# A change to a kernel

A Trainium2 kernel in Tile. Each change is traced through the code before it is run; then its result is given, and at the end why.

## The inputs

From the reference program:

~~~python
D_MODEL = 1024
BATCH = 1
SEQ = 256
DEPTH = 2
DEC_BATCH = 8
DEC_SEQ = 16
PAST_LEN = 512
CHUNK = 64
N_HEADS = 8
N_KV_HEADS = 2
HEAD_DIM = 64
GQA_GROUP = N_HEADS // N_KV_HEADS
ROT_DIM = HEAD_DIM // 4
ROPE_THETA = 500000.0
WINDOW = 128
WIN_CHUNKS = WINDOW // CHUNK
SSM_HEADS = 16
SSM_HEAD_DIM = 64
SSM_INNER = SSM_HEADS * SSM_HEAD_DIM
SSM_GROUPS = 2
SSM_STATE = 128
SSM_CHUNK = 64
CONV_WIDTH = 4
CONV_DIM = SSM_INNER + 2 * SSM_GROUPS * SSM_STATE
GM_WIDTH = 512
GM_GROUPS = 4
GM_GROUP_DIM = GM_WIDTH // GM_GROUPS
GM_CHUNK = 128
D_FF = 4 * D_MODEL
N_BRANCH = 3
Q_W = N_HEADS * HEAD_DIM
KV_W = N_KV_HEADS * HEAD_DIM
N_IN = Q_W + 2 * KV_W + SSM_INNER + CONV_DIM + SSM_HEADS + 2 * GM_WIDTH + N_BRANCH * D_MODEL
EPS = 1e-6
kernel_name = 'hybrid_streaming_encoder_step'
~~~

The reference program's inputs, by name, type and shape:

~~~text
x_prompt: float32 [1, 256, 1024]
x_sample: float32 [8, 16, 1024]
c_prompt: float32 [1, 1024]
c_sample: float32 [8, 1024]
cache_attn_k: float32 [2, 8, 128, 2, 64]
cache_attn_v: float32 [2, 8, 128, 2, 64]
state_ssm: float32 [2, 8, 16, 64, 128]
state_conv: float32 [2, 8, 3, 1536]
w_ada: float32 [2, 1024, 6144]
b_ada: float32 [2, 6144]
g_mix: float32 [2, 1024]
w_in: float32 [2, 1024, 7440]
sinks: float32 [2, 8]
conv_w: float32 [2, 4, 1536]
conv_b: float32 [2, 1536]
dt_bias: float32 [2, 16]
a_log: float32 [2, 16]
d_skip: float32 [2, 16]
ssm_norm_w: float32 [2, 1024]
gm_ln_g: float32 [2, 512]
gm_ln_b: float32 [2, 512]
gm_w_s: float32 [2, 4, 128, 128]
gm_b_s: float32 [2, 4, 128]
w_attn_o: float32 [2, 512, 1024]
w_ssm_o: float32 [2, 1024, 1024]
w_gm_o: float32 [2, 512, 1024]
w_out: float32 [2, 1024, 1024]
g_ff: float32 [2, 1024]
w_ff1: float32 [2, 1024, 4096]
w_ff2: float32 [2, 4096, 1024]
g_final: float32 [1024]
~~~

## The kernel

This version passes the check below.

~~~python
import math
from contextlib import ExitStack
import numpy as np
import concourse.bass as bass
import concourse.tile as tile
from concourse import mybir
from concourse._compat import with_exitstack
F32 = mybir.dt.float32
F32R = mybir.dt.float32r
AF = mybir.ActivationFunctionType
ALU = mybir.AluOpType
AX = mybir.AxisListType
L = 2
D = 1024
T = 384
NC = 10
TM = T + NC
NP = 256
KD = 8
U = 1024
UKV = 544
EPS = 1e-6
GC = math.sqrt(2.0 / math.pi)
NEG = -1e30
AHEAD = 1000
SPARE = [[12 + 6 * n for n in range(12)] + [83 + a * n for n in range(b)] for a, b in ((5, 12), (7, 4))]
def _layout(*fields):
    at, out = 0, {}
    for name, width in fields:
        out[name] = (at, width)
        at += width
    return out, at
SM, SMW = _layout(
    ("b_ada", 48), ("g_mix", 8), ("g_ff", 8), ("ssm_w", 8), ("conv_w", 48), ("conv_b", 12),
    ("dskip", 8), ("sink_s", 2), ("dt_bias", 16), ("a_log", 16), ("sinks", 8),
)
CN, CNW = _layout(
    ("ident", 128), ("t1", 128), ("t1s", 128), ("s1", 128), ("s1s", 128),
    ("sel", 8), ("cos", 24), ("sin", 24),
)
GM, GMW = _layout(("ln_g", 512), ("ln_b", 512), ("bs", 512), ("wp", 512), ("ws", 512))
GROUPS, NU = _layout(
    ("gu", 4), ("gv", 4), ("q", 4), ("xbc", 12), ("gm", 12), ("attn", 12), ("z", 8), ("ssm", 16), ("out", 8), ("ff1", 32), ("ff2", 32),
)
XBC = [0, 1, 2, 3, 8, 10, 4, 5, 6, 7, 9, 11]
ADA = [(k, 8 + k) for k in range(8)] + [(k, k + 1) for k in range(16, 24, 2)] + [(24 + k, 32 + k) for k in range(8)] + [(k, k + 1) for k in range(40, 48, 2)]
@with_exitstack
def trunk_kernel(ctx, tc, x_in, c_in, w_ada, sm_in, gf_in, cn_in, wst, wkv, gmc, kc_in, vc_in, hs_in, cs_in,
                 y_out, kp_out, vp_out, sp_out, ks_out, vs_out, ss_out, co_out, gv_out):
    nc = tc.nc
    pe, act, dve, pool, sp = nc.tensor, nc.scalar, nc.vector, nc.gpsimd, nc.sync
    cpool = ctx.enter_context(tc.tile_pool(name="cpool", bufs=1))
    wpool = ctx.enter_context(tc.tile_pool(name="wpool", bufs=1))
    pspool = ctx.enter_context(tc.tile_pool(name="pspool", bufs=1, space=bass.MemoryType.PSUM))
    ids = [0]
    def nm(s):
        ids[0] += 1
        return f"{s}{ids[0]}"
    def psum(tag, bufs):
        return pspool.tile([128, 512], F32, tag=tag, name=nm(tag), bufs=bufs)
    def acc():
        return psum("acc", 3)
    def mx():
        return psum("mx", 3)
    def yi():
        return psum("yi", 1)
    def yy():
        return psum("yy", 1)
    def mm(out, lhsT, rhs, start, stop):
        pe.matmul(out, lhsT, rhs, start=start, stop=stop, skip_group_check=True)
    def one(shape, name):
        return cpool.tile(list(shape), F32, name=name)
    sc = one([128, KD, 32], "sc")
    cn = one([128, CNW], "cn")
    sm = one([128, L, SMW], "sm")
    gfin = one([128, KD], "gfin")
    x = one([128, KD, T], "x")
    ones = one([128, 128], "ones")
    s1r = cpool.tile([128, 128], F32R, name="s1r")
    eps1 = one([128, 1], "eps1")
    eps4 = one([128, 1], "eps4")
    cpad = one([128, 2, 128], "cpad")
    sp.dma_start(out=sc, in_=c_in)
    for k in range(0, KD, 2):
        sp.dma_start(out=x[:, k:k + 2, :], in_=x_in[:, k:k + 2, :])
    sp.dma_start(out=cn, in_=cn_in)
    sp.dma_start(out=sm, in_=sm_in)
    pool.memset(ones, 1.0)
    pool.memset(eps1, EPS)
    pool.memset(eps4, 4.0 * EPS)
    pool.memset(cpad, 0.0)
    def const(name):
        o, w = CN[name]
        return cn[:, o:o + w]
    ident, t1, t1s, s1, s1s, sel = (const(n) for n in ("ident", "t1", "t1s", "s1", "s1s", "sel"))
    cos, sin = (const(n).rearrange("p (i d) -> p i d", i=3) for n in ("cos", "sin"))
    def small(l, name):
        o, w = SM[name]
        return sm[:, l, o:o + w]
    def transpose(out, in_):
        pe.transpose(out, in_, ident)
    def raw_tile():
        return wpool.tile([128, U], F32, tag="raw", name=nm("raw"), bufs=4)
    def hot():
        return tc.high_priority(offset=AHEAD)
    def split(raw, n, place=None, bufs=4):
        hi = (place or wpool).tile([128, U], F32R, tag="whi", name=nm("whi"), bufs=bufs)
        lo = (place or wpool).tile([128, U], F32R, tag="wlo", name=nm("wlo"), bufs=bufs)
        with hot():
            act.copy(hi[:, :n], raw[:, :n])
            dve.tensor_tensor(lo[:, :n], raw[:, :n], hi[:, :n].bitcast(F32), ALU.subtract)
        return hi[:, :n], lo[:, :n]
    class Stream:
        def __init__(self, l):
            self.l, self.at, self.n, self.ready, self.part = l, {}, 0, [], iter(())
        def unit(self, group, *place):
            if self.ready:
                return self.ready.pop(0)
            n = self.at.get(group, 0)
            self.at[group] = n + 1
            self.n += 1
            if self.n in SPARE[self.l]:
                self.part = ada(*flow[self.l].pop(0))
            next(self.part, None)
            r = raw_tile()
            sp.dma_start(out=r[:, :U], in_=wst[self.l, GROUPS[group][0] + n])
            return split(r, U, *place)
        def fetch(self, group):
            self.ready.append(self.unit(group))
    def f_block(out, w, acts, k0, nk, nk_all):
        whi, wlo = w
        for k in range(nk):
            a, b = whi[:, k * 128:(k + 1) * 128], wlo[:, k * 128:(k + 1) * 128]
            hi, lo = acts[k0 + k]
            mm(out, a, hi, k0 + k == 0, False)
            mm(out, a, lo, False, False)
            mm(out, b, hi, False, k0 + k == nk_all - 1)
    def f_blocks(outs, ws, acts):
        for k in range(KD):
            f_chunk(outs, ws, acts, k)
    def f_chunk(outs, ws, acts, k):
        c = slice(k * 128, (k + 1) * 128)
        hi, lo = acts[k]
        for out, (whi, wlo) in zip(outs, ws):
            mm(out, whi[:, c], hi, k == 0, False)
            mm(out, wlo[:, c], hi, False, False)
        for out, (whi, wlo) in zip(outs, ws):
            mm(out, whi[:, c], lo, False, k == KD - 1)
    def t_group(outs, units, n, kper, acts):
        k = 0
        for whi, wlo in units:
            for kk in range(kper):
                a, b = whi[:, kk * n:(kk + 1) * n], wlo[:, kk * n:(kk + 1) * n]
                hi, lo = acts[k]
                for i in range(3):
                    c = slice(i * 128, (i + 1) * 128)
                    mm(outs[i][:, :n], hi[:, c], a, k == 0, False)
                    mm(outs[i][:, :n], lo[:, c], a, False, False)
                    mm(outs[i][:, :n], hi[:, c], b, False, k == KD - 1)
                k += 1
    def bc(ap, shape, axis):
        return ap.unsqueeze(axis).to_broadcast(list(shape))
    def bt(ap):
        return bc(ap, (128, 8, 16), 2)
    def smp(ap):
        return ap.rearrange("p (b t) -> p b t", b=8)
    def to_hl(hi, lo, t):
        act.copy(hi, t)
        dve.tensor_tensor(lo, t, hi.bitcast(F32), ALU.subtract)
    mod = {}
    def ada(l, a, b, raws=raw_tile, bank=acc):
        if l not in mod:
            mod[l] = cpool.tile([128, 48, NC], F32, tag="mod", name=nm("mod"), bufs=2)
        w = [raws() for _ in range(2)]
        for u in range(2):
            sp.dma_start(out=w[u][:, :U], in_=w_ada[l, ADA.index((a, b)), u])
        yield
        p = bank()
        for u in range(2):
            for k in range(4):
                mm(p[32 * k:32 * k + 32, 0:256], sc[:, 4 * u + k, :], w[u][:, k * 256:(k + 1) * 256], u == 0, u == 1)
        s = ck()[:, 0:256]
        dve.tensor_copy(s, p[:, 0:256])
        yield
        for j in range(2):
            transpose(p[:, 256 + j * 128:384 + j * 128], s[:, j * 128:(j + 1) * 128])
        t = wpool.tile([128, 2, NC], F32, tag="adar", name=nm("adar"), bufs=2)
        dve.tensor_reduce(t, p[:, 256:512].rearrange("p (c k n) -> p c n k", c=2, k=4)[:, :, 0:NC], AX.X, ALU.add)
        two = slice(a, b + 1, b - a)
        dve.tensor_tensor(mod[l][:, two, :], t, bc(small(l, "b_ada")[:, two], (128, 2, NC), 2), ALU.add)
    def finish(step):
        for _ in step:
            pass
    flow = [[(0, *p) for p in ADA[8:]] + [(1, *p) for p in ADA[:8]], [(1, *p) for p in ADA[8:]]]
    def ck():
        return wpool.tile([128, T], F32, tag="ck", name=nm("ck"), bufs=4)
    class Norm:
        def __init__(self):
            self.n, self.parts = 0, []
        def add(self, ap, last_tanh=True):
            t = wpool.tile([128, T], F32, tag="sqa", name=nm("sqa"), bufs=1) if self.n == 0 else ck()
            if self.n < KD - 1:
                act.activation(t, ap, AF.Square)
            else:
                act.activation(t[:, :NP], ap[:, :NP], AF.Square)
                pool.tensor_tensor(t[:, NP:], ap[:, NP:], ap[:, NP:], ALU.mult)
            self.n += 1
            if self.n == 6 and last_tanh:
                act.activation(wpool.tile([128, 1], F32, tag="root", name=nm("root"), bufs=1), t[:, 0:1], AF.Sqrt)
            if 1 < self.n < KD:
                dve.tensor_tensor(self.parts[0], self.parts[0], t, ALU.add)
            else:
                self.parts.append(t)
        def rstd(self, eps):
            p = mx()
            v, r = p[:, 400:403], p[:, :T]
            for j, a in enumerate(self.parts):
                for i in range(3):
                    mm(v[:, i:i + 1], a[:, i * 128:(i + 1) * 128], ones[:, 0:1], j + i == 0, j + i == 3)
            d = wpool.tile([128, 3], F32, tag="sd", name=nm("sd"), bufs=2)
            act.activation(d, v, AF.Sqrt, bias=eps, scale=1.0 / D)
            dve.reciprocal(d, d)
            g = ck()
            for i in range(3):
                c = slice(i * 128, (i + 1) * 128)
                if i == 1:
                    act.mul(g[:, c], ident, d[:, i:i + 1])
                else:
                    dve.tensor_scalar(g[:, c], ident, d[:, i:i + 1], None, ALU.mult)
                mm(r[:, c], ones, g[:, c], True, True)
            return r
    def hchunks(width=T):
        return [
            (wpool.tile([128, TM], F32R, tag="hhi", name=nm("hhi"), bufs=KD)[:, :width],
             wpool.tile([128, TM], F32R, tag="hlo", name=nm("hlo"), bufs=KD)[:, :width])
            for _ in range(KD)
        ]
    def modulated(l, k, rstd, which, gname, out, place):
        hi, lo = out
        c = which * 24 + k
        shift, scale = mod[l][:, c, :], mod[l][:, c + 8, :]
        a = wpool.tile([128, NC], F32, tag="amod", name=nm("amod"), bufs=4)
        dve.tensor_scalar(a, scale, 1.0, small(l, gname)[:, k:k + 1], ALU.add, ALU.mult)
        t = place()[:, :T]
        dve.tensor_tensor(t, x[:, k, :], rstd, ALU.mult)
        s = smp(t[:, NP:])
        pool.tensor_tensor(s, s, bt(a[:, 1:9]), ALU.mult)
        pool.tensor_tensor(s, s, bt(shift[:, 1:9]), ALU.add)
        act.activation(hi[:, :NP], t[:, :NP], AF.Identity, bias=shift[:, 0:1], scale=a[:, 0:1])
        dve.tensor_scalar(t[:, :NP], t[:, :NP], a[:, 0:1], shift[:, 0:1], ALU.mult, ALU.add)
        act.copy(hi[:, NP:], t[:, NP:])
        dve.tensor_tensor(lo, t, hi.bitcast(F32), ALU.subtract)
    class Early:
        def __init__(self, l, which, gname, acts):
            self.l, self.which, self.gname, self.acts = l, which, gname, acts
        def add(self, k):
            hi, lo = self.acts[k]
            c = self.which * 24 + k
            a = wpool.tile([128, NC], F32, tag="amod", name=nm("amod"), bufs=4)
            dve.tensor_scalar(a, mod[self.l][:, c + 8, :], 1.0, small(self.l, self.gname)[:, k:k + 1], ALU.add, ALU.mult)
            s = wpool.tile([128, 128 + NC], F32, tag="rs", name=nm("rs"), bufs=2)
            pool.tensor_tensor(smp(s[:, 0:128]), smp(x[:, k, NP:]), bt(a[:, 1:9]), ALU.mult)
            pool.tensor_copy(s[:, 128:], mod[self.l][:, c, :])
            act.activation(hi[:, :NP], x[:, k, :NP], AF.Identity, scale=a[:, 0:1])
            act.copy(hi[:, NP:], s)
            dve.scalar_tensor_tensor(lo[:, :NP], x[:, k, :NP], a[:, 0:1], hi[:, :NP].bitcast(F32), ALU.mult, ALU.subtract)
            pool.tensor_tensor(lo[:, NP:], s, hi[:, NP:].bitcast(F32), ALU.subtract)
    def settle(p, rstd):
        t = ck()
        s = wpool.tile([128, NC], F32, tag="adat", name=nm("adat"), bufs=2)
        with hot():
            act.copy(s, p[:, T:TM])
            dve.tensor_tensor(t, p[:, :T], rstd, ALU.mult)
            dve.tensor_scalar(t[:, :NP], t[:, :NP], s[:, 0:1], None, ALU.add)
            pool.tensor_tensor(smp(t[:, NP:]), smp(t[:, NP:]), bt(s[:, 1:9]), ALU.add)
        return t
    def entry(l, norm, which, early, place, group):
        ws, ps = [streams[l].unit(group) for _ in range(2)], [mx() for _ in range(2)]
        f_blocks([p[:, :TM] for p in ps], ws, early.acts)
        with tc.high_priority(offset=2 * AHEAD):
            rstd = norm.rstd(eps1)
        rs = ck()
        act.copy(rs, rstd)
        h = hchunks()
        for k in range(KD):
            with tc.high_priority(offset=2 * AHEAD):
                modulated(l, k, rstd, which, early.gname, h[k], place)
        return h, [settle(p, rs) for p in ps]
    def residual(p, k, g):
        t = wpool.tile([128, 128 + NC], F32, tag="rs", name=nm("rs"), bufs=2)[:, 0:128]
        dve.tensor_tensor(smp(t), smp(p[:, NP:T]), bt(g[:, k, 1:9]), ALU.mult)
        dve.scalar_tensor_tensor(x[:, k, :NP], p[:, :NP], g[:, k, 0:1], x[:, k, :NP], ALU.mult, ALU.add)
        dve.tensor_tensor(x[:, k, NP:], x[:, k, NP:], t, ALU.add)
    th = ck()[:, 0:256].rearrange("p (k n) -> p k n", k=KD)
    act.activation(th, sc, AF.Tanh, scale=0.5)
    dve.scalar_tensor_tensor(sc, th, 1.0, sc, ALU.add, ALU.mult)
    dve.tensor_scalar(sc, sc, 0.5, None, ALU.mult)
    streams = [Stream(l) for l in range(L)]
    with tc.tile_pool(name="start", bufs=1) as start:
        def early():
            return start.tile([128, U], F32, tag="early", name=nm("early"), bufs=14)
        norm = Norm()
        for k in range(KD):
            norm.add(x[:, k, :])
        finish(ada(0, 0, 8, early, mx))
        rstd = norm.rstd(eps1)
        h0, first, ws = hchunks(), [acc(), acc(), acc(), yy()], []
        for k in range(KD):
            if k:
                finish(ada(0, k, 8 + k, early, mx))
            modulated(0, k, rstd, 0, "g_mix", h0[k], lambda: start.tile([128, T], F32, tag="h", name=nm("h"), bufs=6))
            if k > 1 and k < 6:
                ws.append(streams[0].unit("gu", start, 4))
            if k == 5:
                for j in range(k):
                    f_chunk([p[:, :T] for p in first], ws, h0, j)
            if k > 4:
                f_chunk([p[:, :T] for p in first], ws, h0, k)
    sp.dma_start(out=gfin, in_=gf_in)
    dve.tensor_copy(s1r, s1)
    def mixers(l, pa, st, h, first):
        def tm(dt=F32):
            return pa.tile([128, 512], dt, tag="tm", name=nm("tm"), bufs=14)
        def quad(dt=F32, width=T):
            return pa.tile([128, 4, TM], dt, tag="quad", name=nm("quad"), bufs=4)[:, :, :width]
        def wide(shape):
            return pa.tile([128, *shape], F32, tag="wide", name=nm("wide"), bufs=3)
        def tiny(shape):
            return pa.tile([128, *shape], F32, tag="tiny", name=nm("tiny"), bufs=8)
        def single(shape, name, dt=F32):
            return pa.tile([128, *shape], dt, tag=name, name=nm(name), bufs=1)
        cols = [slice(i * 128, (i + 1) * 128) for i in range(3)]
        def gelu2(out, p, n):
            a = tm()[:, :n]
            with hot():
                act.activation(a, p, AF.Square)
                dve.tensor_scalar(a, a, GC * 0.044715, GC, ALU.mult, ALU.add)
                dve.tensor_tensor(a, a, p, ALU.mult)
                act.activation(a, a, AF.Tanh)
                dve.scalar_tensor_tensor(out, a, 1.0, p, ALU.add, ALU.mult)
        u = quad()
        ps = [acc() for _ in range(4 - len(first))]
        f_blocks([p[:, :T] for p in ps], [st.unit("gu") for _ in ps], h)
        for c, p in enumerate(first + ps):
            gelu2(u[:, c], p[:, :T], T)
        outs = [mx() for _ in range(3)]
        t_group(outs, [st.unit("gv") for _ in range(4)], 512, 2, h)
        gml = [tm() for _ in range(5)]
        for n, t in enumerate(gml):
            sp.dma_start(out=t, in_=gmc[l, :, n * 512:(n + 1) * 512])
        lg, lb, gbs, wp, ws = gml
        for w, mk in ((wp, t1), (ws, t1s)):
            wv = w.rearrange("p (g t) -> p g t", g=4)
            pool.tensor_tensor(wv, wv, bc(mk, (128, 4, 128), 1), ALU.mult)
        vg = []
        for i in range(3):
            v = tm()
            gelu2(v, outs[i], 512)
            st6 = tiny((6,))
            mv = tiny((2,))
            dve.bn_stats(st6, v)
            dve.bn_aggr(mv, st6)
            vg.append((v, mv))
        for v, mv in vg:
            act.activation(mv[:, 1:2], mv[:, 1:2], AF.Sqrt, bias=eps4)
            dve.reciprocal(mv[:, 1:2], mv[:, 1:2])
            dve.tensor_scalar(v, v, mv[:, 0:1], mv[:, 1:2], ALU.subtract, ALU.mult)
            pool.tensor_tensor(v, v, lg, ALU.mult)
            pool.tensor_tensor(v, v, lb, ALU.add)
        sp.dma_start(out=gv_out[l], in_=vg[2][0])
        outs = [acc() for _ in range(3)]
        units = []
        for n in range(4):
            r = raw_tile()
            sp.dma_start(out=r[:, :UKV], in_=wkv[l, n])
            units.append(split(r, UKV))
        t_group(outs, units, 272, 2, h)
        kv = single((3, 272), "kv")
        for i in range(3):
            with hot():
                act.copy(kv[:, i, :], outs[i][:, :272])
        dt, dta = single((3, 16), "dt"), single((3, 16), "dta")
        nega, raw, e, z, z2 = tiny((16,)), tiny((3, 16)), tiny((3, 16)), tiny((3, 16)), tiny((3, 16))
        act.activation(nega, small(l, "a_log"), AF.Exp)
        dve.tensor_tensor(raw, kv[:, :, 256:272], bc(small(l, "dt_bias"), (128, 3, 16), 1), ALU.add)
        dve.scalar_tensor_tensor(e, raw, -1.0, raw, ALU.mult, ALU.min)
        act.activation(e, e, AF.Exp)
        dve.tensor_scalar(z, e, 2.0, None, ALU.add)
        dve.reciprocal(z, z)
        dve.tensor_tensor(z, z, e, ALU.mult)
        dve.tensor_tensor(z2, z, z, ALU.mult)
        dve.tensor_scalar(e, z2, 1.0 / 15, None, ALU.mult)
        for n in (13, 11, 9, 7, 5, 3):
            dve.scalar_tensor_tensor(e, e, 1.0 / n, z2, ALU.add, ALU.mult)
        dve.scalar_tensor_tensor(e, e, 1.0, z, ALU.add, ALU.mult)
        dve.tensor_scalar(raw, raw, 0.0, None, ALU.max)
        dve.scalar_tensor_tensor(dt, e, 2.0, raw, ALU.mult, ALU.add)
        dve.scalar_tensor_tensor(dta, dt, -1.0, bc(nega, (128, 3, 16), 1), ALU.mult, ALU.mult)
        dtr = single((2, 3, 16), "dtr", F32R)
        to_hl(dtr[:, 0], dtr[:, 1], dta)
        dsel = single((144,), "dsel")
        dve.tensor_tensor(
            dsel[:, 0:128].rearrange("p (b h) -> p b h", b=8), bc(dta[:, 2], (128, 8, 16), 1), bc(sel, (128, 8, 16), 2), ALU.mult)
        dve.tensor_copy(dsel[:, 128:144], dta[:, 1])
        outs = [mx() for _ in range(3)]
        t_group(outs, [st.unit("q") for _ in range(4)], 512, 2, h)
        qs = [tm() for _ in range(3)]
        for i in range(3):
            with hot():
                act.mul(qs[i], outs[i], 0.125)
        def rope(src, heads, i):
            v = src.rearrange("p (h d) -> p h d", d=64)
            x1, x2 = v[:, :, 0:8], v[:, :, 8:16]
            c, s = bc(cos[:, i], (128, heads, 8), 1), bc(sin[:, i], (128, heads, 8), 1)
            t = [pa.tile([128, 8, 8], F32, tag="rt", name=nm("rt"), bufs=4) for _ in range(4)]
            for dst, a, b in zip(t, (x1, x2, x2, x1), (c, s, c, s)):
                pool.tensor_tensor(dst[:, :heads], a, b, ALU.mult)
            pool.tensor_tensor(x1, t[0][:, :heads], t[1][:, :heads], ALU.subtract)
            pool.tensor_tensor(x2, t[2][:, :heads], t[3][:, :heads], ALU.add)
        for i in range(3):
            rope(kv[:, i, 0:128], 2, i)
        for i in range(3):
            rope(qs[i], 8, i)
        for (ko, vo), i in zip(((kp_out, vp_out), (ks_out, vs_out)), (1, 2)):
            sp.dma_start(out=ko[l], in_=kv[:, i, 0:128])
            sp.dma_start(out=vo[l], in_=kv[:, i, 128:256])
        ex = single((240,), "ex")
        ecum = [ex[:, i * 16:i * 16 + 16] for i in range(3)]
        erest = [ex[:, 48 + i * 16:64 + i * 16] for i in range(3)]
        decb = ex[:, 96:224].rearrange("p (b h) -> p b h", b=8)
        etot = ex[:, 224:240]
        def sums():
            p = mx()
            two = dta[:, 0:2].rearrange("p i h -> p (i h)")
            for o, w, r in ((0, t1, two), (32, t1s, dta[:, 2]), (48, s1, two), (80, s1s, dta[:, 2]), (96, ones, dsel)):
                mm(p[:, o:o + r.shape[1]], w, r, True, True)
            act.activation(ex, p[:, 0:240], AF.Exp)
        qT = wide((4, NP))
        qTs = tm().rearrange("p (b g q) -> p b g q", b=8, g=4)
        kT = single((T,), "kT")
        def turn_k():
            p = mx()
            for i in range(3):
                transpose(p[:, cols[i]], kv[:, i, 0:128])
            act.copy(kT, p[:, :T])
        def turn_q(i):
            p = mx()
            for g in range(4):
                transpose(p[:, g * 128:(g + 1) * 128], qs[i][:, g * 128:(g + 1) * 128])
            if i < 2:
                act.copy(qT[:, :, cols[i]], p.rearrange("p (g t) -> p g t", g=4))
            else:
                act.copy(qTs.rearrange("p b g q -> p g b q"), p.rearrange("p (g b q) -> p g b q", g=4, b=8))
        ghi, glo = quad(F32R), quad(F32R)
        gm = [(ghi[:, g], glo[:, g]) for g in range(4)]
        def mix(i):
            gb = gbs.rearrange("p (g t) -> p g t", g=4)
            w = ws if i == 2 else wp
            p = mx()
            for g in range(4):
                c = slice(g * 128, (g + 1) * 128)
                mm(p[:, c], vg[i][0][:, c], w[:, c], True, True)
            t = tm()
            tv = t.rearrange("p (g t) -> p g t", g=4)
            if i < 2:
                dve.tensor_tensor(t, p, gbs, ALU.add)
            else:
                dve.tensor_tensor(
                    t.rearrange("p (g b q) -> p g b q", g=4, b=8), p.rearrange("p (g b q) -> p g b q", g=4, b=8),
                    bc(gb[:, :, 0:16], (128, 4, 8, 16), 2), ALU.add)
            dve.scalar_tensor_tensor(tv, u[:, :, cols[i]], 0.5, tv, ALU.mult, ALU.mult)
            to_hl(ghi[:, :, cols[i]], glo[:, :, cols[i]], tv)
        ahi, alo = quad(F32R), quad(F32R)
        def softmax_rows(pt, n, sink, e):
            m, den, es = tiny((4,)), tiny((4,)), tiny((4,))
            dve.tensor_reduce(m[:, :n], pt, AX.X, ALU.max)
            dve.tensor_tensor(m[:, :n], m[:, :n], sink, ALU.max)
            dve.tensor_scalar(m[:, :n], m[:, :n], -1.0, None, ALU.mult)
            dve.tensor_tensor(es[:, :n], m[:, :n], sink, ALU.add)
            act.activation(es[:, :n], es[:, :n], AF.Exp)
            for g in range(n):
                act.activation(e[:, g], pt[:, g], AF.Exp, bias=m[:, g:g + 1], accum_out=den[:, g:g + 1])
            dve.tensor_tensor(den[:, :n], den[:, :n], es[:, :n], ALU.add)
            dve.reciprocal(den[:, :n], den[:, :n])
            return den[:, :n]
        def scores(i, g0, ng, nk):
            pk = [mx().rearrange("p (g k) -> p g k", g=ng) for _ in range(2)]
            for kh in range(2):
                r = slice(64 * kh, 64 * kh + 64)
                for g in range(ng):
                    mm(pk[kh][:, g], qT[r, g0 + g, cols[i]], kT[r, 0:nk], True, True)
            es = []
            for kh in range(2):
                dve.memset(pk[kh][0:64, :, nk - 64:nk], NEG)
                if i == 1:
                    dve.memset(pk[kh][64:128, :, 0:64], NEG)
                e = tm().rearrange("p (g k) -> p g k", g=ng)
                den = softmax_rows(pk[kh], ng, small(l, "sinks")[:, kh * 4 + g0:kh * 4 + g0 + ng], e)
                pool.tensor_tensor(e, e, bc(den, (128, ng, nk), 2), ALU.mult)
                es.append(e)
            return es
        def turn_p(i, ng, es, kh):
            pts = []
            for kt in range(i + 1):
                p = mx()
                for g in range(ng):
                    transpose(p[:, g * 128:(g + 1) * 128], es[kh][:, g, kt * 128:(kt + 1) * 128])
                pt = tm()
                act.copy(pt[:, :ng * 128], p[:, :ng * 128])
                pts.append(pt)
            return pts
        def values(i, ng, po, kh, pts):
            for kt, pt in enumerate(pts):
                mm(po[64 * kh:64 * kh + 64, :ng * 128], kv[:, kt, 128 + 64 * kh:192 + 64 * kh], pt[:, :ng * 128],
                   kt == 0, kt == i)
        def attended(i, g0, ng, po):
            pv = po[:, :ng * 128].rearrange("p (g t) -> p g t", g=ng)
            act.copy(ahi[:, g0:g0 + ng, cols[i]], pv)
            dve.tensor_tensor(alo[:, g0:g0 + ng, cols[i]], pv, ahi[:, g0:g0 + ng, cols[i]].bitcast(F32), ALU.subtract)
        def attn_sample():
            kc, vc = wide((8, 144)), wide((8, 128))
            sp.dma_start(out=kc[:, :, 0:128], in_=kc_in[l])
            sp.dma_start(out=vc, in_=vc_in[l])
            pool.tensor_copy(kc[:, :, 128:144], smp(kT[:, NP:]))
            pcs, pns = [tm() for _ in range(2)], [tm() for _ in range(2)]
            for kh in range(2):
                pool.memset(pns[kh], 0.0)
            for hf in range(2):
                pk = [mx()[:, 0:288].rearrange("p (r k) -> p r k", r=2) for _ in range(2)]
                for kh in range(2):
                    w = slice(64 * kh, 64 * kh + 64)
                    for r in range(2):
                        for b2 in range(2):
                            b = (hf * 2 + r) * 2 + b2
                            mm(pk[kh][64 * b2:64 * b2 + 64, r], qTs[w, b].rearrange("p g q -> p (g q)"), kc[w, b], True, True)
                for kh in range(2):
                    e = tm()[:, 0:288].rearrange("p (r k) -> p r k", r=2)
                    den = softmax_rows(pk[kh], 2, small(l, "sink_s")[:, kh:kh + 1].to_broadcast([128, 2]), e)
                    pc = pcs[kh].rearrange("p (r k) -> p r k", r=4)[:, hf * 2:hf * 2 + 2]
                    pool.tensor_tensor(pc, e[:, :, 0:128], bc(den, (128, 2, 128), 2), ALU.mult)
                    for b2 in range(2):
                        w = slice(64 * b2, 64 * b2 + 64)
                        for r in range(2):
                            pr = hf * 2 + r
                            o = pr * 128 + (2 * pr + b2) * 16
                            dve.tensor_scalar(pns[kh][w, o:o + 16], e[w, r, 128:144], den[w, r:r + 1], None, ALU.mult)
                yield
            po = yi()
            for kh in range(2):
                w = slice(64 * kh, 64 * kh + 64)
                pts = []
                for src in (pns[kh], pcs[kh]):
                    p = mx()
                    for r in range(4):
                        transpose(p[:, r * 128:(r + 1) * 128], src[:, r * 128:(r + 1) * 128])
                    pt = tm()
                    act.copy(pt, p)
                    pts.append(pt)
                yield
                mm(po[w, :], kv[:, 2, 128 + 64 * kh:192 + 64 * kh], pts[0], True, False)
                for b in range(8):
                    c = slice(b * 64, (b + 1) * 64)
                    mm(po[w, c], vc[:, b, w], pts[1][:, c], False, True)
            pv = po.rearrange("p (b g q) -> p g b q", b=8, g=4)
            for g in range(4):
                o = smp(ahi[:, g, NP:])
                act.copy(o, pv[:, g])
                dve.tensor_tensor(smp(alo[:, g, NP:]), pv[:, g], o.bitcast(F32), ALU.subtract)
        attn = [(ahi[:, g], alo[:, g]) for g in range(4)]
        cst, cout = single((12, 8, 3), "cst"), single((12, 9, 3), "cout")
        sp.dma_start(out=cst, in_=cs_in[l])
        cwh = single((60,), "cwh")
        o = SM["conv_w"][0]
        dve.tensor_scalar(cwh, sm[:, l, o:o + 60], 0.5, None, ALU.mult)
        cw, cb = cwh[:, 0:48].rearrange("p (c i) -> p c i", c=12), cwh[:, 48:60]
        xs = {}
        def conv(c):
            side()
            p = acc()
            f_block(p[:, :T], st.unit("xbc"), h, 0, KD, KD)
            xp = tm()[:, 0:411]
            xsm = xp[:, 259:411].rearrange("p (b t) -> p b t", b=8)
            pool.memset(xp[:, 0:3], 0.0)
            pool.tensor_copy(xsm[:, :, 0:3], cst[:, c])
            with hot():
                act.copy(xp[:, 3:259], p[:, :NP])
                act.copy(xsm[:, :, 3:19], smp(p[:, NP:T]))
            pool.tensor_copy(cout[:, c, 0, :], xp[:, 256:259])
            pool.tensor_copy(cout[:, c, 1:9, :], xsm[:, :, 16:19])
            y = tm()
            n = slice(0, 408)
            act.activation(y[:, n], xp[:, n], AF.Identity, bias=cb[:, c:c + 1], scale=cw[:, c, 0:1])
            for i in range(1, 4):
                dve.scalar_tensor_tensor(y[:, n], xp[:, i:i + 408], cw[:, c, i:i + 1], y[:, n], ALU.mult, ALU.add)
            act.activation(xp[:, n], y[:, n], AF.Tanh)
            q = pa.tile([128, T], F32, tag="xs" if c < 8 else "bc", name=nm("xs"), bufs=8 if c < 8 else 4)
            dve.scalar_tensor_tensor(q[:, :NP], xp[:, :NP], 1.0, y[:, :NP], ALU.add, ALU.mult)
            ths, ys = (a[:, 259:411].rearrange("p (b t) -> p b t", b=8)[:, :, 0:16] for a in (xp, y))
            dve.scalar_tensor_tensor(smp(q[:, NP:]), ths, 1.0, ys, ALU.add, ALU.mult)
            xs[c] = q
        def heads(ap):
            return ap.rearrange("p (h d) -> p h d", h=8)
        def hb_(ap):
            return bc(ap, (128, 8, 64), 2)
        def ssd(g):
            Bf, Cf = xs[8 + g], xs[10 + g]
            hs = slice(8 * g, 8 * g + 8)
            half = slice(g * 512, (g + 1) * 512)
            bts = single((3, 128), "bts")
            p = mx()
            for i in range(3):
                transpose(p[:, cols[i]], Bf[:, cols[i]])
            act.copy(bts, p[:, :T].rearrange("p (i n) -> p i n", i=3))
            btr = single((2, 128), "btr", F32R)
            to_hl(btr[:, 0], btr[:, 1], bts[:, 2])
            for q in range(2):
                o = cpad[:, q].rearrange("p (r q t) -> p r q t", r=4, q=2)[:, :, q]
                pool.tensor_copy(o, Cf[:, NP:].rearrange("p (r q t) -> p r q t", r=4, q=2)[:, :, q])
            cbm = single((3, 128), "cbm")
            p = mx()
            for i in range(3):
                mm(p[:, cols[i]], Bf[:, cols[i]], Cf[:, cols[i]], True, True)
            dve.tensor_tensor(cbm[:, 0:2], p[:, 0:256].rearrange("p (i n) -> p i n", i=2), bc(t1, (128, 2, 128), 1), ALU.mult)
            dve.tensor_tensor(cbm[:, 2], p[:, 256:384], t1s, ALU.mult)
            xdt, xde = [], []
            def scaled(i):
                p = mx()
                for c in range(4):
                    transpose(p[:, c * 128:(c + 1) * 128], xs[4 * g + c][:, cols[i]])
                a, b = tm(), tm()
                dve.tensor_tensor(heads(a), heads(p), hb_(dt[:, i, hs]), ALU.mult)
                pool.tensor_tensor(heads(b), heads(a), hb_(erest[i][:, hs]), ALU.mult)
                xdt.append(a)
                xde.append(b)
            scaled(0)
            yield
            scaled(1)
            scaled(2)
            s0, sl = tm(), tm()
            p = mx()
            mm(p, bts[:, 0], xde[0], True, True)
            act.copy(s0, p)
            yield
            p = mx()
            mm(p, bts[:, 1], xde[1], True, True)
            pool.tensor_tensor(heads(sl), heads(s0), hb_(etot[:, hs]), ALU.mult)
            dve.tensor_tensor(sl, sl, p, ALU.add)
            sp.dma_start(out=sp_out[l, :, half], in_=sl)
            yin = {1: tm()}
            p = mx()
            mm(p, Cf[:, 128:256], s0, True, True)
            dve.tensor_tensor(heads(yin[1]), heads(p), hb_(ecum[1][:, hs]), ALU.mult)
            xr = [tm(F32R) for _ in range(2)]
            to_hl(xr[0], xr[1], xde[2])
            def decay(hq, i):
                h0 = 8 * g + 4 * hq
                rs = [tm(F32R).rearrange("p (h t) -> p h t", h=4) for _ in range(2)]
                for j, e in enumerate((pool, dve)):
                    e.tensor_tensor(
                        rs[j], bc(t1, (128, 4, 128), 1), bc(dtr[:, j, i, h0:h0 + 4].bitcast(F32), (128, 4, 128), 2), ALU.mult)
                return rs
            def mask(hq, i, rs):
                p = mx()
                for j in range(2):
                    mm(p, s1r, rs[j].rearrange("p h t -> p (h t)"), j == 0, j == 1)
                m = tm().rearrange("p (h t) -> p h t", h=4)
                act.activation(m, p.rearrange("p (h t) -> p h t", h=4), AF.Exp)
                dve.tensor_tensor(m, m, bc(cbm[:, i], (128, 4, 128), 1), ALU.mult)
                return m
            def within(hq, i, m):
                p = yy()
                yb = [p[:, c * 128:(c + 1) * 128] for c in range(2)]
                for c in range(2):
                    for hh in range(2):
                        o = (4 * hq + 2 * c + hh) * 64
                        mm(yb[c][64 * hh:64 * hh + 64], xdt[i][:, o:o + 64], m[:, 2 * c + hh], c == 0, i == 0)
                if i:
                    for c in range(2):
                        o = (2 * hq + c) * 128
                        mm(yb[c], yin[i][:, o:o + 128], ident, False, True)
                for c in range(2):
                    k = 4 * g + 2 * hq + c
                    y = xs[k][:, cols[i]]
                    dve.scalar_tensor_tensor(y, y, small(l, "dskip")[:, k:k + 1], yb[c], ALU.mult, ALU.add)
            py = yi()
            def sample(n, b, hb):
                r = slice(32 * (b // 2), 32 * (b // 2) + 32)
                hn = tm()
                mm(py[r, :], cpad[:, b % 2, r], hb, n < 4, n >= 4)
                bm = pa.tile([128, 2, 128], F32R, tag="bm", name=nm("bm"), bufs=2)
                dve.tensor_scalar(bm, btr.bitcast(F32), sel[:, b:b + 1], None, ALU.mult)
                p = mx()
                mm(p, bm[:, 0], xr[0], True, False)
                mm(p, bm[:, 0], xr[1], False, False)
                mm(p, bm[:, 1], xr[0], False, True)
                pool.tensor_tensor(heads(hn), heads(hb), hb_(decb[:, b, hs]), ALU.mult)
                dve.tensor_tensor(hn, hn, p, ALU.add)
                sp.dma_start(out=ss_out[l, :, b, half], in_=hn)
            def state(b):
                hb = tm()
                sp.dma_start(out=hb, in_=hs_in[l, :, b, half])
                return hb
            todo = [(0, 0), (1, 0), (0, 1), (1, 1), (0, 2), (1, 2)]
            order = (0, 2, 4, 6, 1, 3, 5, 7)
            hb, rs, m = state(order[0]), decay(*todo[0]), None
            yield
            for n, b in enumerate(order):
                if n < 7:
                    nxt = state(order[n + 1])
                if m is not None:
                    within(*todo[n - 1], m)
                    m = None
                if n < 4:
                    m = mask(*todo[n], rs)
                    if n < 3:
                        rs = decay(*todo[n + 1])
                sample(n, b, hb)
                hb = nxt
                yield
            yin[2] = tm()
            dve.tensor_tensor(heads(yin[2]), heads(py), hb_(ecum[2][:, hs]), ALU.mult)
            ms = [mask(*a, decay(*a)) for a in todo[4:]]
            yield
            for a, m in zip(todo[4:], ms):
                within(*a, m)
        def chores():
            yield
            sums()
            turn_k()
            mix(0)
            yield
            turn_q(0)
            mix(1)
            yield
            a = (0, 0, 4, 128)
            es = scores(*a)
            turn_q(1)
            mix(2)
            yield
            pts = [turn_p(0, 4, es, kh)for kh in range(2)]
            turn_q(2)
            yield
            po = yi()
            for kh in range(2):
                values(0, 4, po, kh, pts[kh])
            attended(0, 0, 4, po)
            for g0 in (0, 2):
                es = scores(1, g0, 2, 256)
                yield
                po = yi()
                pts = turn_p(1, 2, es, 0)
                yield
                values(1, 2, po, 0, pts)
                pts = turn_p(1, 2, es, 1)
                yield
                values(1, 2, po, 1, pts)
                attended(1, g0, 2, po)
            yield from attn_sample()
            yield from ssd(0)
            yield from ssd(1)
        work = chores()
        def side():
            next(work, None)
        for c in XBC:
            conv(c)
        sp.dma_start(out=co_out[l], in_=cout)
        mgt = [wide((3, T)) for _ in range(3)]
        mg = [mgt[k // 3][:, k % 3] for k in range(KD)]
        def gate(group):
            side()
            p = acc()
            f_block(p[:, :T], st.unit(group), h, 0, KD, KD)
            t = ck()
            with hot():
                act.activation(t, p[:, :T], AF.Tanh, scale=0.5)
            return t
        def half_branch(group, acts, first):
            for n in range(0, KD, 2):
                gs = [gate(group), gate(group)]
                side()
                whi, wlo = st.unit(group)
                for j in range(2):
                    p = acc()
                    f_block(p[:, :T], (whi[:, j * 512:(j + 1) * 512], wlo[:, j * 512:(j + 1) * 512]), acts, 0, 4, 4)
                    o = mg[n + j] if first else gs[j]
                    with hot():
                        dve.scalar_tensor_tensor(o, gs[j], 1.0, p[:, :T], ALU.add, ALU.mult)
                    if not first:
                        pool.tensor_tensor(mg[n + j], mg[n + j], o, ALU.add)
        half_branch("gm", gm, True)
        half_branch("attn", attn, False)
        sq = Norm()
        sh, sl = [quad(F32R), quad(F32R)], [quad(F32R), quad(F32R)]
        ssm = [(sh[c // 4][:, c % 4], sl[c // 4][:, c % 4]) for c in range(KD)]
        for c in range(KD):
            side()
            p = acc()
            f_block(p[:, :T], st.unit("z"), h, 0, KD, KD)
            t = ck()
            with hot():
                act.activation(t, p[:, :T], AF.Tanh, scale=0.5)
                dve.scalar_tensor_tensor(t, t, 1.0, p[:, :T], ALU.add, ALU.mult)
            if c == 4:
                for _ in work:
                    pass
            dve.tensor_tensor(xs[c], xs[c], t, ALU.mult)
            sq.add(xs[c], False)
            w = small(l, "ssm_w")[:, c:c + 1]
            act.mul(ssm[c][0], xs[c], w)
            dve.scalar_tensor_tensor(ssm[c][1], xs[c], w, ssm[c][0].bitcast(F32), ALU.mult, ALU.subtract)
        rs = tm()[:, :T]
        act.copy(rs, sq.rstd(eps4))
        gs = [gate("ssm") for _ in range(2)]
        m2 = hchunks()
        for n in range(KD):
            g = gs.pop(0)
            p = acc()
            f_block(p[:, :T], st.unit("ssm"), ssm, 0, KD, KD)
            if n < KD - 2:
                gs.append(gate("ssm"))
            with hot():
                dve.scalar_tensor_tensor(g, g, 1.0, p[:, :T], ALU.add, ALU.mult)
            pool.tensor_tensor(g, g, rs, ALU.mult)
            dve.tensor_tensor(mg[n], mg[n], g, ALU.add)
            to_hl(m2[n][0], m2[n][1], mg[n])
        gh = cpool.tile([128, KD, NC], F32, tag="gh", name=nm("gh"), bufs=1)
        dve.tensor_scalar(gh, mod[l][:, 16:24, :], 0.5, None, ALU.mult)
        norm = Norm()
        xh, xl = [[quad(F32R, TM) for _ in range(2)] for _ in range(2)]
        early = Early(l, 1, "g_ff", [(xh[k // 4][:, k % 4], xl[k // 4][:, k % 4]) for k in range(KD)])
        for n in range(KD):
            p = acc()
            f_block(p[:, :T], st.unit("out"), m2, 0, KD, KD)
            residual(p, n, gh)
            norm.add(x[:, n, :])
            early.add(n)
        return norm, early
    def mlp(l, pb, st, h, first):
        f = []
        ps = [acc() for _ in range(2)]
        f_blocks([p[:, :T] for p in ps], [st.unit("ff1") for _ in ps], h)
        ps = first + ps
        for n in range(32):
            if n < 4:
                p = ps[n]
            else:
                p = acc()
                f_block(p[:, :T], st.unit("ff1"), h, 0, KD, KD)
            t = ck()
            act.activation(t, p[:, :T], AF.Relu)
            dve.tensor_tensor(t, t, t, ALU.mult)
            hi = pb.tile([128, T], F32R, tag="fhi", name=nm("fhi"), bufs=32)
            lo = pb.tile([128, T], F32R, tag="flo", name=nm("flo"), bufs=32)
            to_hl(hi, lo, t)
            f.append((hi, lo))
        norm = Norm()
        early = Early(1, 0, "g_mix", hchunks(TM)) if not l else None
        for n in range(KD):
            p = acc()
            for q in range(4):
                f_block(p[:, :T], st.unit("ff2"), f, q * 8, 8, 32)
            residual(p, n, mod[l][:, 40:48, :])
            norm.add(x[:, n, :])
            if not l:
                early.add(n)
        return norm, early
    for l in range(L):
        with tc.tile_pool(name=f"pa{l}", bufs=1, reuse_waits="tile") as pa:
            if l:
                h0, first = entry(l, norm, 0, early, lambda: pa.tile([128, 512], F32, tag="tm", name=nm("tm"), bufs=14), "gu")
            norm, early = mixers(l, pa, streams[l], h0, first)
        with tc.tile_pool(name=f"pb{l}", bufs=1, reuse_waits="tile") as pb:
            h, first = entry(l, norm, 1, early, ck, "ff1")
            norm, early = mlp(l, pb, streams[l], h, first)
    rstd = norm.rstd(eps1)
    for k in range(KD):
        dve.scalar_tensor_tensor(x[:, k, :], x[:, k, :], gfin[:, k:k + 1], rstd, ALU.mult, ALU.mult)
        sp.dma_start(out=y_out[:, k, :], in_=x[:, k, :])
def _blocks(w):
    l, k, n = w.shape
    return w.reshape(l, k // 128, 128, n // 128, 128).transpose(0, 3, 2, 1, 4).reshape(l, n // 128, 128, k)
def _rows(w, per):
    l, k, n = w.shape
    return w.reshape(l, k // 128 // per, per, 128, n).transpose(0, 1, 3, 2, 4).reshape(l, k // 128 // per, 128, per * n)
def _pairs(w):
    b = _blocks(w)
    l, n, p, k = b.shape
    return b.reshape(l, n // 2, 2, p, k).transpose(0, 1, 3, 2, 4).reshape(l, n // 2, p, 2 * k)
def _host(i):
    f = np.float32
    ins = {k: np.asarray(v) for k, v in i.items()}
    xa = np.concatenate([ins["x_prompt"][0], ins["x_sample"].reshape(128, D)])
    o = {"x": xa.T.reshape(KD, 128, T).transpose(1, 0, 2)}
    c = np.zeros((D, 32), f)
    c[:, 0] = ins["c_prompt"][0]
    c[:, 1:9] = ins["c_sample"].T
    o["c"] = c.reshape(KD, 128, 32).transpose(1, 0, 2)
    wa = ins["w_ada"].reshape(L, 2, 4, 128, 48, 128)
    o["w_ada"] = np.stack([wa[:, :, :, :, list(p)].transpose(0, 1, 3, 2, 4, 5).reshape(L, 2, 128, U) for p in ADA], axis=1)
    def cols(v):
        return v.reshape(L, -1, 128).transpose(0, 2, 1)
    def rep(v):
        return np.broadcast_to(v[:, None, :], (L, 128, v.shape[-1]))
    sinks = ins["sinks"]
    srow = np.arange(128) % 64 // 16
    s = {
        "b_ada": cols(ins["b_ada"]), "g_mix": cols(ins["g_mix"]), "g_ff": cols(ins["g_ff"]), "ssm_w": cols(ins["ssm_norm_w"]),
        "conv_w": ins["conv_w"].reshape(L, 4, 12, 128).transpose(0, 3, 2, 1).reshape(L, 128, 48),
        "conv_b": cols(ins["conv_b"]), "dskip": cols(np.repeat(ins["d_skip"], 64, axis=1)),
        "sink_s": np.stack([sinks[:, k * 4 + srow] for k in range(2)], axis=2),
        "dt_bias": rep(ins["dt_bias"]), "a_log": rep(ins["a_log"]), "sinks": rep(sinks),
    }
    o["sm"] = np.concatenate([s[n] for n in SM], axis=2).transpose(1, 0, 2)
    o["gf"] = ins["g_final"].reshape(KD, 128).T
    a = np.arange(128)
    same = a[:, None] // 16 == a[None, :] // 16
    le, gt = a[:, None] <= a[None, :], a[:, None] > a[None, :]
    pos = np.stack([a, a + 128, 512 + a % 16], axis=1).astype(f)
    inv = (f(500000.0) ** (-np.arange(8, dtype=f) * f(2.0 / 16))).astype(f)
    ang = (pos[:, :, None] * inv).astype(f).astype(np.float64)
    k = {
        "ident": np.eye(128), "t1": le, "t1s": le & same, "s1": gt, "s1s": gt & same,
        "sel": a[:, None] // 16 == np.arange(8),
        "cos": np.cos(ang).reshape(128, 24), "sin": np.sin(ang).reshape(128, 24),
    }
    o["cn"] = np.concatenate([k[n].astype(f) for n in CN], axis=1)
    w = ins["w_in"]
    q = w[:, :, 0:512].reshape(L, D, 2, 4, 64).transpose(0, 1, 3, 2, 4).reshape(L, D, 512)
    o["wkv"] = _rows(np.concatenate([w[:, :, 512:768], w[:, :, 3328:3344]], axis=2), 2)
    xbc = _blocks(w[:, :, 1792:3328])[:, XBC]
    gates = _blocks(w[:, :, 4368:7440])
    wo = ins["w_attn_o"].reshape(L, 2, 4, 64, D).transpose(0, 2, 1, 3, 4).reshape(L, 512, D)
    ao, go, so = _pairs(wo), _pairs(ins["w_gm_o"]), _blocks(ins["w_ssm_o"])
    def half(g, b):
        out = []
        for n in range(4):
            out += [g[:, 2 * n], g[:, 2 * n + 1], b[:, n]]
        return np.stack(out, axis=1)
    gs = gates[:, 8:16]
    ss = np.stack([gs[:, 0], gs[:, 1]] + [a[:, n] for k in range(6) for a, n in ((so, k), (gs, k + 2))] + [so[:, 6], so[:, 7]], axis=1)
    ff2 = ins["w_ff2"].reshape(L, 4, 8, 128, 8, 128).transpose(0, 4, 1, 3, 2, 5).reshape(L, 32, 128, U)
    g = {
        "gu": _blocks(w[:, :, 3344:3856]), "gv": _rows(w[:, :, 3856:4368], 2), "q": _rows(q, 2), "xbc": xbc,
        "gm": half(gates[:, 16:24], go), "attn": half(gates[:, 0:8], ao), "z": _blocks(w[:, :, 768:1792]), "ssm": ss,
        "out": _blocks(ins["w_out"]), "ff1": _blocks(ins["w_ff1"]), "ff2": ff2,
    }
    o["wst"] = np.concatenate([g[n] for n in GROUPS], axis=1)
    gw = ins["gm_w_s"]
    wp = gw.transpose(0, 3, 1, 2).reshape(L, 128, 512)
    wsm = np.zeros((L, 128, 4, 128), f)
    for b in range(8):
        r = slice(b * 16, b * 16 + 16)
        wsm[:, r, :, r] = gw[:, :, 0:16, 0:16].transpose(0, 3, 1, 2)
    o["gmc"] = np.concatenate([rep(ins["gm_ln_g"]), rep(ins["gm_ln_b"]), rep(ins["gm_b_s"].reshape(L, 512)), wp, wsm.reshape(L, 128, 512)], axis=2)
    o["kc"] = ins["cache_attn_k"].reshape(L, 8, 128, 128).transpose(0, 3, 1, 2)
    o["vc"] = ins["cache_attn_v"].reshape(L, 8, 128, 128).transpose(0, 2, 1, 3)
    o["hs"] = ins["state_ssm"].reshape(L, 8, 1024, 128).transpose(0, 3, 1, 2)
    o["cs"] = ins["state_conv"].reshape(L, 8, 3, 12, 128).transpose(0, 4, 3, 1, 2)
    return o
_INS = ["x", "c", "w_ada", "sm", "gf", "cn", "wst", "wkv", "gmc", "kc", "vc", "hs", "cs"]
_OUTS = [
    ("y", (128, KD, T)), ("kp", (L, 128, 128)), ("vp", (L, 128, 128)), ("sp", (L, 128, 1024)),
    ("ks", (L, 128, 128)), ("vs", (L, 128, 128)), ("ss", (L, 128, 8, 1024)), ("co", (L, 128, 12, 9, 3)), ("gv", (L, 128, 512)),
]
def kernel(**inputs):
    import concourse.bacc as _bacc
    from concourse.bass_utils import run_bass_kernel_spmd as _run
    nc = _bacc.Bacc("TRN2", target_bir_lowering=False, num_devices=1)
    host = _host(inputs)
    arrays, args = {}, []
    for name in _INS:
        a = np.ascontiguousarray(host[name])
        arrays[f"in_{name}_dram"] = a
        args.append(nc.dram_tensor(f"in_{name}_dram", a.shape, F32, kind="ExternalInput").ap())
    for name, shape in _OUTS:
        args.append(nc.dram_tensor(f"out_{name}_dram", shape, F32, kind="ExternalOutput").ap())
    with tile.TileContext(nc) as tc:
        trunk_kernel(tc, *args)
    r = _run(nc, [arrays], core_ids=[0])
    g = {name: np.asarray(r.results[0][f"out_{name}_dram"]) for name, _ in _OUTS}
    y = g["y"].transpose(2, 1, 0).reshape(T, D)
    sp = g["sp"].transpose(0, 2, 1).reshape(L, 1, 16, 64, 128)
    ss = g["ss"].transpose(0, 2, 3, 1).reshape(L, 8, 16, 64, 128)
    co = g["co"].transpose(0, 3, 4, 2, 1).reshape(L, 9, 3, 1536)
    kv = [g[n].reshape(L, 1, 128, 2, 64) for n in ("kp", "vp")]
    ks = [g[n].reshape(L, 8, 16, 2, 64) for n in ("ks", "vs")]
    out = (
        y[:NP].reshape(1, NP, D), y[NP:].reshape(8, 16, D), kv[0], kv[1], sp, co[:, 0:1],
        ks[0], ks[1], ss, co[:, 1:9], g["gv"].reshape(L, 8, 16, 512),
    )
    return tuple(np.ascontiguousarray(v) for v in out)
~~~

## The check

Each version is built for the chip and then run in the instruction-level simulator with its race detector on. The run must end, and the outputs must be finite and agree with the reference within bounds. A version can fail by a data race, a semaphore race, a deadlock, NaN or inf, wrong values, a read of memory that it has not written, or a refusal by the build. The simulator fills memory that was never written with NaN and refuses most reads of bytes that still belong to an earlier tile. Tile gives a tile its slot at its first write; tiles of one tag take their slots in the order in which the code first writes them, while other ready work may be reordered; a deadlock over slots is found when the kernel is built.

## Change 1, to the kernel above

~~~diff
--- before.py
+++ after.py
@@ -275,17 +275,27 @@
             pool.tensor_tensor(smp(t[:, NP:]), smp(t[:, NP:]), bt(s[:, 1:9]), ALU.add)
         return t
     def entry(l, norm, which, early, place, group):
-        ws, ps = [streams[l].unit(group) for _ in range(2)], [mx() for _ in range(2)]
-        f_blocks([p[:, :TM] for p in ps], ws, early.acts)
+        ps = [yi(), yy(), mx(), mx()]
+        outs = [p[:, :TM] for p in ps]
+        f_blocks(outs[:2], [streams[l].unit(group) for _ in range(2)], early.acts)
         with tc.high_priority(offset=2 * AHEAD):
             rstd = norm.rstd(eps1)
-        rs = ck()
+        rs = wpool.tile([128, T], F32, tag="sqa", name=nm("sqa"), bufs=1)
         act.copy(rs, rstd)
         h = hchunks()
-        for k in range(KD):
+        def full(k):
             with tc.high_priority(offset=2 * AHEAD):
                 modulated(l, k, rstd, which, early.gname, h[k], place)
-        return h, [settle(p, rs) for p in ps]
+        apart = which == 1
+        if apart:
+            for k in range(KD):
+                full(k)
+        ws = [streams[l].unit(group) for _ in range(2)]
+        for k in range(KD):
+            f_chunk(outs[2:], ws, early.acts, k)
+            if not apart:
+                full(k)
+        return h, (settle(p, rs) for p in ps)
     def residual(p, k, g):
         t = wpool.tile([128, 128 + NC], F32, tag="rs", name=nm("rs"), bufs=2)[:, 0:128]
         dve.tensor_tensor(smp(t), smp(p[:, NP:T]), bt(g[:, k, 1:9]), ALU.mult)
@@ -339,9 +349,7 @@
                 act.activation(a, a, AF.Tanh)
                 dve.scalar_tensor_tensor(out, a, 1.0, p, ALU.add, ALU.mult)
         u = quad()
-        ps = [acc() for _ in range(4 - len(first))]
-        f_blocks([p[:, :T] for p in ps], [st.unit("gu") for _ in ps], h)
-        for c, p in enumerate(first + ps):
+        for c, p in enumerate(first):
             gelu2(u[:, c], p[:, :T], T)
         outs = [mx() for _ in range(3)]
         t_group(outs, [st.unit("gv") for _ in range(4)], 512, 2, h)
@@ -839,10 +847,9 @@
         f = []
         ps = [acc() for _ in range(2)]
         f_blocks([p[:, :T] for p in ps], [st.unit("ff1") for _ in ps], h)
-        ps = first + ps
         for n in range(32):
-            if n < 4:
-                p = ps[n]
+            if n < 6:
+                p = next(first) if n < 4 else ps[n - 4]
             else:
                 p = acc()
                 f_block(p[:, :T], st.unit("ff1"), h, 0, KD, KD)
~~~

### Trace

1. The hunks, in order.
 - `entry`: four outputs `[yi(), yy(), mx(), mx()]` replace two `mx()`. `rs` moves from tag `ck` to `sqa` (bufs=1). Two more `unit` calls follow. `full(k)` runs before the second pair when `which == 1`, and between its chunks otherwise. The result becomes a lazy generator of `settle`.
 - `mixers`: the loop that made up missing `gu` blocks goes; `enumerate(first)` remains.
 - `mlp`: `ps = first + ps` goes; trips 0..3 take `next(first)` and trips 4, 5 take `ps[n - 4]`.

2. Unit counts. `gu` has 4 units. Layer 0 takes them in the start block at k=2..5, where `first` is the list of three `acc` and one `yy`, so the removed code would have made none. Layer 1 now takes 4 in `entry`. For `ff1`, `entry` takes 4, `mlp` takes 2, and trips 6..31 take 26, which makes 32. Every index in `wst` is read once and in order. Trips 4 and 5 use the two `acc` blocks, which are units 4 and 5. The totals agree.

3. Could the spare `ada` work now come too late? `self.n` counts the same units in the same order. Units before `ff1` number 4+4+4+12+12+12+8+16+8 = 80. The twelfth spare starts at 78, and its third part, which writes `mod`, runs at 80. That twelfth pair is ADA[19], columns 31 and 39, which `full(7)` with `which=1` reads. It is written before `entry` begins.
 Spare 83 now starts inside `entry`: raws at 83, matmuls on `acc` and a `ck` copy at 84, transposes at 85 in `mlp`. It yields gate columns for `ff2` only. `acc` then holds that bank and the two of `ps`, three of three, and the first is freed by the reduction at 85, which needs nothing from `ps`. Raw slots at 83 and 84 are w0, w1, r83, r84, four of four; r85 needs any one of them free, and w0 is freed by the matmuls at 84. Neither ring closes on itself.

4. PSUM `mx`, three buffers. The tiles of `ps[2:]` are made before the bank of `norm.rstd`, but their first writes are in `f_chunk(outs[2:], ...)`, later. First-write order is therefore the `rstd` bank, then `ps[2]`, then `ps[3]`. Could `rstd` starve? Earlier `mx` users are done: the last one in `mixers` is `sq.rstd(eps4)`, copied out by `act.copy(rs, ...)`, and `mlp` uses none. Three live banks fit.
 The next `mx` requests are the three `gv` outputs in `mixers`. By then the loop `for c, p in enumerate(first)` has run all four `settle` calls, so the readers of `ps[2]` and `ps[3]` precede those writes in the code; `rstd`'s readers are the eight `full` calls and the `rs` copy, also earlier. In `mlp` no `mx` is taken before the final `rstd`.

5. `yi` and `yy`, one buffer each. In `mixers` the `work` generator is drained at `c == 4` of the z loop, so their last readers (`yin[2]` and `within`) come before `entry`. Between layers nothing else holds them. In layer 1 the next `yi` request is in `chores`, after all four settles. Each of the four outputs has its own bank, so `k == 0` start flags clear no other group: the Trainium skill's PSUM page makes the start flag clear the bits of the whole bank on the quadrants its output touches, and here one group owns each bank. The width is TM = 394 columns, 1576 bytes, within 2 KiB.

6. The overlap that matters: layer 1's `early.acts` are `hchunks(TM)`, eight `hhi` and eight `hlo`, with bufs=KD=8. `h = hchunks()` reuses those slots.
 - k=0: `f_chunk(outs[2:], ws, early.acts, 0)` reads acts[0], then `full(0)` first writes h[0] into that slot.
 - k=4: acts[4] is read by the pair, then replaced.
 - k=7: likewise.
 The first pair's `f_blocks` reads all eight chunks earlier. Can high priority move `full(k)` ahead of the chunk? A slot is given only once the earlier tile's accessors are done, and `f_chunk(k)` is traced first. Does `f_chunk(k)` need `full(j)` in return? It needs `ws`, the old acts and its PSUM bank only. `f_chunk(k)` never reads h, so there is no cycle.
 With `which == 1` all eight `full` calls precede the second pair. There the acts are `quad` tiles of `pa`, in different slots from `h`; the `hhi` slots held `m2`, whose reads by the `out` blocks are over. No acts[k] is overwritten early.

7. Those `quad` acts are read after `pa` has closed and `pb` has opened. The first `pb` writes are `fhi`/`flo` in `mlp`, traced after every `f_chunk` in `entry`, and the `place` of this entry is `ck`, not `pb`. With `reuse_waits="tile"` the overlapping bytes wait for the tile readers. The reads stay in the same region of code as the earlier `f_blocks`.

8. `rs` on `sqa`, one slot. Its earlier holder is `parts[0]`, last read by the ones-matmuls in `rstd`; the copy depends on the end of that chain. Shape [128, T] matches. Is there a later `Norm().add` that claims `sqa` before the lazy settles? In `mixers`, `sq = Norm()` comes long after `enumerate(first)`; in `mlp`, `norm = Norm()` comes after 32 trips. The last `settle` is at n=3. No circular wait.

9. `ck`, four slots. For `which == 1`: `g`, eight `modulated` tiles, the `ada` copy at unit 84, then pairs (settled p, relu t). At n=0 the live set is `s` (until the transposes of unit 85), p and t: three. p is freed by the relu and t by `to_hl`. In layer 1 each settled tile is freed by its `gelu2`. `adat` has two buffers and is consumed within each settle. `whi` has four: two pairs fill it, and the first pair is freed by the first `f_blocks`.

10. Values and legality. Rows 256..383 of a settled block are W·(x·a)·rstd plus the shift columns at T..TM, and prompt rows add `s[:, 0:1]`; blocks 2 and 3 formerly used `h` directly, which is the same algebra with the same hi/lo products. `early.acts` are TM wide, so the shift columns exist for the new pair. `settle` reads PSUM on ScalarE and VectorE; GpSimd sees only SBUF `t` and `s`. `gelu2` and the relu now take an SBUF operand, which is legal. The generator is consumed exactly four times in both places, and `rs` is bound before use.

11. Weighing. No fault was found. The riskiest new access is `full(k)` writing into the `hhi`/`hlo` slot of `early.acts[k]` in layer 1, closed because a slot is given only once the earlier tile's accessors, `f_chunk(outs[2:], ws, early.acts, k)` among them, are done. What remains is a slot cycle through `ck` or `raw` under reordering, which the counts do not support. The forecast is a pass.

Verdict before the run: it passes the check (chance of passing: 87 in 100).

### Result

The version passed the check.

## Why change 1 passed

A near version deadlocked:

~~~text
DeadlockException: Deadlock detected!
Tile ck1032_5179 (needed by I-5182, InstTensorTensor from kernel.py::273) is waiting for a slot of tag 'ck' of pool 'wpool' (bufs=4); all of that tag's slots are held by ck1026_5161, ck1028_5167, ck1030_5173, ck993_5063.
Tile acc1068_5332 (needed by I-5343, InstMatmult from kernel.py::70) is waiting for a slot of tag 'acc' of pool 'pspool' (bufs=3); all of that tag's slots are held by acc1034_5185, acc1035_5186, acc1061_5294.
Tile whi1103_5507 (needed by I-5509, InstTensorCopy from kernel.py::110) is waiting for a slot of tag 'whi' of pool 'wpool' (bufs=4); all of that tag's slots are held by whi1072_5339, whi1081_5388, whi1089_5431, whi1096_5469.
[cut]
~~~

From that version to this one:

~~~diff
--- before.py
+++ after.py
@@ -281,13 +281,20 @@
         with tc.high_priority(offset=2 * AHEAD):
             rstd = norm.rstd(eps1)
-        for out in outs[2:]:
-            f_block(out, streams[l].unit(group), early.acts, 0, KD, KD)
-        rs = ck()
+        rs = wpool.tile([128, T], F32, tag="sqa", name=nm("sqa"), bufs=1)
         act.copy(rs, rstd)
         h = hchunks()
-        for k in range(KD):
+        def full(k):
             with tc.high_priority(offset=2 * AHEAD):
                 modulated(l, k, rstd, which, early.gname, h[k], place)
-        return h, [settle(p, rs) for p in ps]
+        apart = which == 1
+        if apart:
+            for k in range(KD):
+                full(k)
+        ws = [streams[l].unit(group) for _ in range(2)]
+        for k in range(KD):
+            f_chunk(outs[2:], ws, early.acts, k)
+            if not apart:
+                full(k)
+        return h, (settle(p, rs) for p in ps)
     def residual(p, k, g):
         t = wpool.tile([128, 128 + NC], F32, tag="rs", name=nm("rs"), bufs=2)[:, 0:128]
@@ -343,7 +350,5 @@
                 dve.scalar_tensor_tensor(out, a, 1.0, p, ALU.add, ALU.mult)
         u = quad()
-        ps = [acc() for _ in range(4 - len(first))]
-        f_blocks([p[:, :T] for p in ps], [st.unit("gu") for _ in ps], h)
-        for c, p in enumerate(first + ps):
+        for c, p in enumerate(first):
             gelu2(u[:, c], p[:, :T], T)
         outs = [mx() for _ in range(3)]
@@ -843,8 +848,7 @@
         ps = [acc() for _ in range(2)]
         f_blocks([p[:, :T] for p in ps], [st.unit("ff1") for _ in ps], h)
-        ps = first + ps
         for n in range(32):
             if n < 6:
-                p = ps[n]
+                p = next(first) if n < 4 else ps[n - 4]
             else:
                 p = acc()
~~~

The place that could break is tag `ck`, which has four slots, at the entry to `mlp`. A settled block keeps its slot until `act.activation(t, p[:, :T], AF.Relu)` has read it, and that relu writes a fresh `ck()` tile. Tiles of one tag are first written in code order.

The near version ran `[settle(p, rs) for p in ps]` with `rs = ck()`. Its ids fit: ck993 is `rs`, sixteen `hchunks` tiles and eight `amod`/`ck` pairs follow, then ck1026, ck1028 and ck1030 are settled blocks. The fourth, ck1032, waits at the multiply by `rstd`. `rs` stays held until that multiply. The three blocks stay held for relus whose output tiles queue behind ck1032. That is a ring. The `acc` and `whi` lines are likely consequences.

Here `(settle(p, rs) for p in ps)` with `next(first)` makes one block per trip. Its relu and `to_hl` follow before the next block, so block and relu tile take two slots, three with the `ada` copy. `rs` sits in `sqa`. Moving `rs` alone would not be enough: four blocks would fill the tag before the first relu's tile (not run).

The original kernel settled two blocks: `rs` and the two blocks take three slots, so the second multiply runs and frees `rs` without waiting for a relu.

On a chip. No chip run of this version is shown, and a pass in the simulator leaves that open.

The trace in hindsight. Step 9 decided it: its `ck` count at n=0, the `ada` copy, the settled block and the relu tile, is three of four, and it names the transposes of unit 85, the relu and `to_hl` as what frees them. Recounted: 80 units before `ff1`, 4+2+26 = 32 in it, ADA[19] being columns 31 and 39 written at unit 80, and 394 columns at 1576 bytes.

Step 11 put the `hhi` overwrite first as the riskiest access; the near run shows the tighter place was `ck`, which step 11 kept only as its remaining doubt. The pass settles the doubts over slot rings in `ck`, `raw` and `acc`. No step rested on left-out lines.

To carry over. When a change lets more tiles of one tag wait for a consumer that itself needs a slot of that tag, count the waiting tiles, any operand held in the tag, and the consumer's tile against `bufs`. Check whether producers run all at once or one per consumer, since a list in place of a generator alters that count.
